# A change to a kernel

A Trainium2 kernel in Tile. Each change is traced through the code before it is run; then its result is given, and at the end why.

## The inputs

From the reference program:

~~~python
D_MODEL = 2048
BATCH = 1
SEQ = 256
DEPTH = 1
D_MIX = D_MODEL
GM_GROUPS = 8
GM_DIM = 128
GM_WIDTH = GM_GROUPS * GM_DIM
CHUNK = 128
NA_HEADS = 16
HEAD_DIM = 64
NA_WIDTH = NA_HEADS * HEAD_DIM
IN_WIDTH = 2 * GM_WIDTH + 3 * NA_WIDTH
GRID_W = 64
NA_ROWS = 8
NA_COLS = 16
N_KEYS = 128
N_EXPERTS = N_KEYS * N_KEYS
PEER_HEADS = 8
PEER_QDIM = 256
PEER_QHALF = PEER_QDIM // 2
PEER_TOPK = 16
PEER_CHUNK = 128
ALPHA = (2.0 * DEPTH) ** 0.25
BETA = (8.0 * DEPTH) ** -0.25
LN_EPS = 1e-5
kernel_name = "hymba_gmlp_natten_peer_deepnorm"
_first_inputs = setup_inputs
_narrow_inputs = setup_inputs
~~~

The reference program's inputs, by name, type and shape:

~~~text
x: float32 [1, 256, 2048]
w_in: float32 [1, 2048, 5120]
b_in: float32 [1, 5120]
v_norm_g: float32 [1, 1024]
v_norm_b: float32 [1, 1024]
w_spatial: float32 [1, 8, 128, 128]
b_spatial: float32 [1, 8, 128]
rpb: float32 [1, 16, 15, 31]
w_out: float32 [1, 2048, 2048]
b_out: float32 [1, 2048]
ln1_g: float32 [1, 2048]
ln1_b: float32 [1, 2048]
peer_wq: float32 [1, 2048, 2048]
peer_subkeys: float32 [1, 8, 2, 128, 128]
peer_u: float32 [1, 16384, 2048]
peer_v: float32 [1, 16384, 2048]
ln2_g: float32 [1, 2048]
ln2_b: float32 [1, 2048]
~~~

## The kernel

This version passes the check below. Parts that the changes do not touch are left out, as marked.

~~~python
from contextlib import ExitStack
import numpy as np
import concourse.bass as bass
import concourse.tile as tile
from concourse import mybir
from concourse._compat import with_exitstack
F32 = mybir.dt.float32
F32R = mybir.dt.float32r
I32 = mybir.dt.int32
U32 = mybir.dt.uint32
AF = mybir.ActivationFunctionType
OP = mybir.AluOpType
AX = mybir.AxisListType
P = 128
T = 256
D = 2048
KD = D // P
GRP = 8
NH = 16
HD = 64
PH = 8
TK = 16
NKEY = 128
ALPHA = 2.0 ** 0.25
EPS = 1e-5
LOW = -3.0e38
RAW_BUFS = 4
LOOK = 4
V_ORDER = list(range(64, 128)) + list(range(64))
HEAD = 3
KEPT = 8
class Unit:
    __slots__ = ("mm", "pre", "post", "early", "dest")
    def __init__(self, mm, pre=None, post=None, early=None, dest=None):
        self.mm, self.pre, self.post, self.early, self.dest = mm, pre, post, early, dest
@with_exitstack
def tile_encoder_block(ctx: ExitStack, tc: tile.TileContext, a, out):
    nc = tc.nc
    vec, act, pool, pe = nc.vector, nc.scalar, nc.gpsimd, nc.tensor
    const = ctx.enter_context(tc.tile_pool(name="const", bufs=1))
    xsp = ctx.enter_context(tc.tile_pool(name="xsp", bufs=1))
    rawp = ctx.enter_context(tc.tile_pool(name="rawp", bufs=RAW_BUFS))
    hlp = ctx.enter_context(tc.tile_pool(name="hlp", bufs=LOOK + 1))
    dram = ctx.enter_context(tc.tile_pool(name="dram", bufs=1, space=bass.MemoryType.DRAM))
    psp = ctx.enter_context(tc.tile_pool(name="psp", bufs=1, space=bass.MemoryType.PSUM))
    ctx.enter_context(tc.manual_schedule())
    def bank(i):
        return psp.tile([P, 512], F32, name=f"bank{i}", tag=f"bank{i}")
    def const_tile(shape, name, dt=F32):
        return const.tile(shape, dt, name=name, tag=name)
    def load_const(name, shape, src):
        t = const_tile(shape, name)
        pool.dma_start(t, src)
        return t
    def row_bcast(ap1d, n):
        return bass.AP(tensor=ap1d.tensor, offset=ap1d.offset, ap=[[0, P], [1, n]])
    loads, units = [], []
    def add_stream(src, us):
        assert len(us) == 2 * src.shape[0]
        for r in range(src.shape[0]):
            loads.append(src[r])
        units.extend(us)
    state = dict(split=0, mm=0, load=0)
    raws, HL = {}, {}
    lanes = {}
    posts = []
    def emit_load():
        r = state["load"]
        if r >= len(loads):
            return
        t = rawp.tile([P, 1024], F32, name="raw", tag="raw")
        nc.sync.dma_start(t, loads[r])
        raws[r] = t
        state["load"] += 1
    def emit_split():
        n = state["split"]
        if n >= len(units):
            return
        if units[n].early:
            units[n].early()
        r, h = divmod(n, 2)
        raw = raws[r][:, h * 512:(h + 1) * 512]
        if units[n].dest:
            H, L = units[n].dest()
        else:
            H = hlp.tile([P, 512], F32R, name="H", tag="H")
            L = hlp.tile([P, 512], F32R, name="L", tag="L")
        act.activation(H, raw, AF.Copy)
        vec.tensor_tensor(L, raw, H.bitcast(F32), op=OP.subtract)
        HL[n] = (H, L)
        state["split"] += 1
        if h == 1:
            del raws[r]
            emit_load()
    def step_lanes():
        for key in list(lanes):
            q = lanes[key]
            while q:
                try:
                    next(q[0])
                    break
                except StopIteration:
                    q.pop(0)
            if not q:
                del lanes[key]
    def add_bg(key, gen):
        lanes.setdefault(key, []).append(gen)
    def drain_lanes():
        while lanes:
            step_lanes()
    def flush_posts():
        now = posts[:]
        del posts[:]
        for f in now:
            f()
    def run_units(upto):
        while state["mm"] < upto:
            while state["split"] <= state["mm"] + LOOK and state["split"] < len(units):
                emit_split()
            n = state["mm"]
            u = units[n]
            if u.pre:
                u.pre()
            H, L = HL.pop(n)
            if u.mm:
                u.mm(H, L)
            flush_posts()
            if u.post:
                posts.append(u.post)
            state["mm"] += 1
            step_lanes()
    xs = {}
    def new_x():
        xs["H"] = xsp.tile([P, KD, T], F32R, name="xH", tag="xH")
        xs["L"] = xsp.tile([P, KD, T], F32R, name="xL", tag="xL")
    new_x()
    def stationary_units(bank_of, finish):
        st = {}
        us = []
        for j in range(4):
            def pre(j=j):
                if j == 0:
                    st["ps"] = bank_of()
            def mm(H, L, j=j):
                ps = st["ps"][:, :T]
                for i in range(4):
                    k = 4 * j + i
                    h, l = H[:, i * P:(i + 1) * P], L[:, i * P:(i + 1) * P]
                    pe.matmul(ps, lhsT=h, rhs=xs["H"][:, k, :], start=k == 0, stop=False)
                    pe.matmul(ps, lhsT=h, rhs=xs["L"][:, k, :], start=False, stop=False)
                    pe.matmul(ps, lhsT=l, rhs=xs["H"][:, k, :], start=False, stop=k == KD - 1)
            us.append(Unit(mm, pre=pre, post=(lambda: finish(st.pop("ps"))) if j == 3 else None))
        return us
    def moving_unit(sH, sL, dst, first, last, tbs=(0, 1)):
        def mm(H, L):
            for tb in tbs:
                h, l, ps = sH(tb), sL(tb), dst(tb)
                pe.matmul(ps, lhsT=h, rhs=H, start=first, stop=False)
                pe.matmul(ps, lhsT=l, rhs=H, start=False, stop=False)
                pe.matmul(ps, lhsT=h, rhs=L, start=False, stop=last)
        return mm
    pre_stack = ExitStack()
    prem = pre_stack.enter_context(tc.tile_pool(name="prem", bufs=1))
    mixH = prem.tile([P, KD, T], F32R, name="mixH")
    mixL = prem.tile([P, KD, T], F32R, name="mixL")
    res = prem.tile([P, 2, D], F32, name="res")
    q_stack = ExitStack()
    preq = q_stack.enter_context(tc.tile_pool(name="preq", bufs=1))
    qT = preq.tile([P, GRP, T], F32, name="qT")
    kT = preq.tile([P, GRP, T], F32, name="kT")
    val = preq.tile([P, 2, 1024], F32, name="val")
    vg = preq.tile([P, 2, 1024], F32, name="vg")
    uT = preq.tile([P, GRP, T], F32, name="uT")
    wsT = preq.tile([P, GRP, P], F32, name="wsT")
    bsb = preq.tile([P, GRP, P], F32, name="bsb")
    vng = preq.tile([P, 1024], F32, name="vng")
    vnb = preq.tile([P, 1024], F32, name="vnb")
    rr = {"n": 0}
    free_banks = [0, 1, 2, 7]
    def next_bank():
        i = free_banks[rr["n"] % 4]
        rr["n"] += 1
        return bank(i)
    def q_finish(b):
        def f(ps):
            vec.tensor_scalar(qT[:, b, :], ps[:, :T], binT[:, b:b + 1], HD ** -0.5, op0=OP.add, op1=OP.mult)
        return f
    def k_finish(b):
        def f(ps):
            vec.tensor_scalar(kT[:, b, :], ps[:, :T], binT[:, 8 + b:9 + b], None, op0=OP.add)
            if b == 0:
                add_bg("att1", pause(4))
            for h in range(2):
                add_bg("att%d" % h, attention(h, 2 * b + h))
        return f
    def u_finish(b):
        def f(ps):
            act.activation(uT[:, b, :], ps[:, :T], AF.Gelu, bias=binT[:, 16 + b:17 + b], scale=1.0)
        return f
    def moving_units(cg, dest, after):
        st = {}
        us = []
        def fin():
            for tb in range(2):
                vec.tensor_tensor(dest(tb), st[tb], st["b"], op=OP.add)
            if after:
                after()
        for k in range(KD):
            def pre(k=k):
                if k == 0:
                    st[0], st[1] = next_bank(), next_bank()
                    st["b"] = preq.tile([P, 512], F32, name="brow", tag="brow", bufs=1)
                    nc.sync.dma_start(st["b"], row_bcast(a["b_row"][cg], 512))
# ... lines 214 to 219 left out
    def ln_scale(st, n):
        mv = const.tile([P, 2], F32, name="mv", tag="mv", bufs=2)
        vec.bn_aggr(mv, st[:, :n, :])
        sd = const.tile([P, 1], F32, name="sd", tag="sd", bufs=2)
        act.activation(sd, mv[:, 1:2], AF.Sqrt, bias=epst, scale=1.0)
        rs = const.tile([P, 1], F32, name="rs", tag="rs", bufs=2)
        vec.reciprocal(rs, sd)
        return mv, rs
    att_stack = ExitStack()
    attp = att_stack.enter_context(tc.tile_pool(name="attp", bufs=2))
    biases = {}
    def load_bias(h):
        if h < NH and h not in biases:
            t = attp.tile([P, 2, T], F32, name="abias", tag="abias", bufs=3)
            nc.sync.dma_start(t, a["bias"][h])
            biases[h] = t
    def attention(lane, h):
# ... lines 237 to 245 left out
        s2 = attp.tile([P, 2, T], F32, name="s2", tag="s2")
        mx = attp.tile([P, 2], F32, name="mx", tag="mx")
        sm = attp.tile([P, 2], F32, name="sm", tag="sm")
# ... lines 249 to 251 left out
        nm = attp.tile([P, 2], F32, name="nm", tag="nm")
# ... lines 253 to 259 left out
        rc = attp.tile([P, 2], F32, name="rc", tag="rc")
# ... lines 261 to 269 left out
        pT = attp.tile([P, 2, T], F32, name="pT", tag="pT")
# ... lines 271 to 279 left out
        vec.tensor_tensor(mixL[o:o + HD, GRP + j, :], pv[o:o + HD, :T],
                          mixH[o:o + HD, GRP + j, :].bitcast(F32), op=OP.subtract)
    def pause(n):
        for _ in range(n):
            yield
    def v_norm():
        for tb in range(2):
# ... lines 287 to 289 left out
        mr = []
        for tb in range(2):
            st = const.tile([P, 2, 6], F32, name="bst", tag="bst", bufs=2)
# ... lines 293 to 296 left out
        for tb in range(2):
# ... lines 298 to 308 left out
    def spatial(g):
        ps = bank(5 + g % 2)
        for n in range(2):
            pe.matmul(ps[:, n * P:(n + 1) * P], lhsT=vg[:, n, g * P:(g + 1) * P], rhs=wsT[:, g, :],
                      start=True, stop=True)
        yield
        sv = attp.tile([P, 2, P], F32, name="sv", tag="sv")
        vec.tensor_tensor(sv, ps[:, :T].rearrange("p (n q) -> p n q", n=2),
                          bsb[:, None, g, :].to_broadcast([P, 2, P]), op=OP.add)
        mx = attp.tile([P, T], F32, name="mixraw", tag="mixraw")
        vec.tensor_tensor(mx, sv.rearrange("p n q -> p (n q)"), uT[:, g, :], op=OP.mult)
        yield
        act.activation(mixH[:, g, :], mx, AF.Copy)
        yield
        vec.tensor_tensor(mixL[:, g, :], mx, mixH[:, g, :].bitcast(F32), op=OP.subtract)
        yield
    mixps = {}
    def wout_units(dcs):
        us = []
        for k in range(KD):
            for dc in dcs:
                def pre(k=k, dc=dc):
                    if k == 0:
                        for tb in range(2):
                            mixps[tb, dc] = bank((0, 1, 2, 7, 3, 4, 5, 6)[dc * 2 + tb])
                us.append(Unit(
                    moving_unit(lambda tb, k=k: mixH[:, k, tb * P:(tb + 1) * P],
                                lambda tb, k=k: mixL[:, k, tb * P:(tb + 1) * P],
                                lambda tb, dc=dc: mixps[tb, dc], k == 0, k == KD - 1),
                    pre=pre, post=(lambda dc=dc: add_bg("mix", mix_done(dc))) if k == KD - 1 else None))
        return us
    def mix_done(dc):
        for tb in range(2):
            s = res[:, tb, dc * 512:(dc + 1) * 512]
            vec.tensor_tensor(s, mixps[tb, dc], s, op=OP.add)
            yield
            vec.bn_stats(x1st[tb][:, dc, :], s)
            yield
    x1st = {}
    scores = {}
    top = {}
    def wq_finish(b):
        def f(ps):
            qs = topp.tile([P, T], F32, name="qs", tag="qs", bufs=2)
            act.activation(qs, ps[:, :T], AF.Copy)
            def later():
                yield
                sp = bank(6)
                for tb in range(2):
                    pe.matmul(sp[:, tb * P:(tb + 1) * P], lhsT=qs[:, tb * P:(tb + 1) * P], rhs=subT[:, b, :],
                              start=True, stop=True)
                yield
                act.activation(scores["s"][:, :, b, :], sp[:, :T].rearrange("p (t n) -> p t n", t=2), AF.Copy)
                if b % 2 == 1:
                    for tb in range(2):
                        add_bg("topk", topk(tb, b // 2))
                if b == 15:
                    add_bg("topk", gates())
                yield
            add_bg("score", later())
        return f
    def topk(tb, h):
        tv = topp.tile([P, 2, TK], F32, name="tv", tag="tv", bufs=2)
        ti = topp.tile([P, 2, TK], U32, name="ti", tag="ti", bufs=2)
        tif = topp.tile([P, 2, TK], F32, name="tif", tag="tif", bufs=2)
        for p in range(2):
            s = scores["s"][:, tb, 2 * h + p, :]
            s2 = topp.tile([P, NKEY], F32, name="s2k", tag="s2k", bufs=2)
            vec.max(tv[:, p, 0:8], s)
            vec.max_index(ti[:, p, 0:8], tv[:, p, 0:8], s)
            vec.match_replace(out=s2, in_to_replace=tv[:, p, 0:8], in_values=s, imm_value=LOW)
            yield
            vec.max(tv[:, p, 8:16], s2)
            vec.max_index(ti[:, p, 8:16], tv[:, p, 8:16], s2)
            yield
        vec.tensor_copy(tif, ti)
        cand = topp.tile([P, TK, TK], F32, name="cand", tag="cand", bufs=2)
        vec.tensor_tensor(cand, tv[:, 0, :, None].to_broadcast([P, TK, TK]),
                          tv[:, 1, None, :].to_broadcast([P, TK, TK]), op=OP.add)
        yield
        cf = cand.rearrange("p a b -> p (a b)")
        cand2 = topp.tile([P, TK * TK], F32, name="cand2", tag="cand2", bufs=2)
        best = top["best"][:, tb, h, :]
        pos = topp.tile([P, TK], U32, name="pos", tag="pos", bufs=2)
        vec.max(best[:, 0:8], cf)
        vec.max_index(pos[:, 0:8], best[:, 0:8], cf)
        yield
        vec.match_replace(out=cand2, in_to_replace=best[:, 0:8], in_values=cf, imm_value=LOW)
        vec.max(best[:, 8:16], cand2)
        yield
        vec.max_index(pos[:, 8:16], best[:, 8:16], cand2)
        pp = topp.tile([P, 2, TK], U32, name="pp", tag="pp", bufs=2)
        vec.tensor_scalar(pp[:, 0, :], pos, 4, None, op0=OP.logical_shift_right)
        vec.tensor_scalar(pp[:, 1, :], pos, 15, None, op0=OP.bitwise_and)
        pf = topp.tile([P, 2, TK], F32, name="pf", tag="pf", bufs=2)
        vec.tensor_copy(pf, pp)
        yield
        for p in range(2):
            oh = topp.tile([P, TK, TK], F32, name="oh", tag="oh", bufs=2)
            vec.tensor_tensor(oh, pf[:, p, :, None].to_broadcast([P, TK, TK]),
                              iota[:, None, 0:TK].to_broadcast([P, TK, TK]), op=OP.is_equal)
            vec.tensor_tensor(oh, oh, tif[:, p, None, :].to_broadcast([P, TK, TK]), op=OP.mult)
            yield
            vec.tensor_reduce(top["i%d" % p][:, tb, h, :], oh, axis=AX.X, op=OP.add)
            yield
    def gates():
        for tb in range(2):
            b = top["best"][:, tb, :, :]
            e = topp.tile([P, PH, TK], F32, name="ge", tag="ge", bufs=2)
            vec.tensor_tensor(e, b, b[:, :, 0:1].to_broadcast([P, PH, TK]), op=OP.subtract)
            act.activation(e, e, AF.Exp)
            yield
            sm = topp.tile([P, PH], F32, name="gs", tag="gs", bufs=2)
            vec.tensor_reduce(sm, e, axis=AX.X, op=OP.add)
            vec.reciprocal(sm, sm)
            vec.tensor_tensor(b, e, sm[:, :, None].to_broadcast([P, PH, TK]), op=OP.mult)
            yield
        for n, src in (("i0", "i0"), ("i1", "i1"), ("g", "best")):
            ps = bank(7)
            for tb in range(2):
                pe.transpose(ps[:, tb * P:(tb + 1) * P], top[src][:, tb].rearrange("p h k -> p (h k)"), ident)
            yield
            act.activation(slot[n], ps[:, :T], AF.Copy)
            yield
        top["done"] = True
    S = {}
    done = dict(b=0, t=0)
    def s_ap(b):
        return S[b // 64][:, b % 64, :]
    def u_finish_block(b):
        def f(ps):
            nt = done["t"]
            if nt < T:
                act.activation(s_ap(b)[:, nt:], ps[:, nt:T], AF.Gelu)
            if nt:
                g = const.tile([P, T], F32, name="gel", tag="wk2")
                act.activation(g[:, :nt], ps[:, :nt], AF.Gelu)
                def gate():
                    vec.tensor_tensor(s_ap(b)[:, :nt], s_ap(b)[:, :nt], g[:, :nt], op=OP.mult)
                posts.append(gate)
            done["b"] += 1
        return f
    def token_group(tg):
        t0 = 4 * tg
        A = const.tile([P, 4, NKEY], F32, name="ohA", tag="wk0")
        B = const.tile([P, 4, NKEY], F32, name="ohB", tag="wk1")
        for i in range(4):
            vec.tensor_scalar(B[:, i, :], iota, slot["i1"][:, t0 + i:t0 + i + 1], slot["g"][:, t0 + i:t0 + i + 1],
                              op0=OP.is_equal, op1=OP.mult)
            if i % 2:
                yield
        vec.tensor_tensor(A, iota[:, None, :].to_broadcast([P, 4, NKEY]),
                          slot["i0"][:, t0:t0 + 4, None].to_broadcast([P, 4, NKEY]), op=OP.is_equal)
        yield
        yield
        ps = bank(2 + tg % 2)
        for i in range(4):
            pe.matmul(ps[:, i * P:(i + 1) * P], lhsT=A[:, i, :], rhs=B[:, i, :], start=True, stop=True)
        yield
        nb = done["b"]
        done["t"] = t0 + 4
        for sidx in range(2):
            lo, hi = 64 * sidx, 64 * sidx + 64
            src = ps.rearrange("p (t b) -> p b t", t=4)
            m = min(max(nb, lo), hi)
            if m > lo:
                d = S[sidx][:, 0:m - lo, t0:t0 + 4]
                vec.tensor_tensor(d, d, src[:, lo:m, :], op=OP.mult)
            if m < hi:
                act.activation(S[sidx][:, m - lo:64, t0:t0 + 4], src[:, m:hi, :], AF.Copy)
    W = {}
    def w_split(key, b, n, keep):
        def f():
            assert done["t"] == T and done["b"] > b
            w = (fin["keep"]("W%d" % n, [P, 2, T]) if keep
                 else const.tile([P, 2, T], F32R, name="w", tag="wk%d" % (n % 3)))
            wh, wl = w[:, 0, :], w[:, 1, :]
            act.activation(wh, s_ap(b), AF.Copy)
            vec.tensor_tensor(wl, s_ap(b), wh.bitcast(F32), op=OP.subtract)
            W[key] = (wh, wl)
        return f
    yps = {}
    def v_units(dcs, held=0):
        us = []
        for n, b in enumerate(V_ORDER):
            keep = n >= NKEY - held
            for dc in dcs:
                def pre(n=n, dc=dc):
                    if n == 0:
                        for tb in range(2):
                            yps[tb, dc] = bank((4, 5, 6, 7, 0, 1, 2, 3)[dc * 2 + tb])
                def mm(H, L, n=n, dc=dc, key=(dcs[0], b), keep=keep):
                    def part(tbs, last):
                        moving_unit(lambda tb: W[key][0][:, tb * P:(tb + 1) * P],
                                    lambda tb: W[key][1][:, tb * P:(tb + 1) * P],
                                    lambda tb: yps[tb, dc], n == 0, last, tbs)(H, L)
                    if keep:
                        part((0,), n == NKEY - 1)
                        fin["rest"].append(lambda: part((1,), n == NKEY - 1))
                    else:
                        part((0, 1), n == NKEY - 1)
                us.append(Unit(
                    mm, pre=pre, early=w_split((dcs[0], b), b, n + (NKEY if dcs[0] else 0), keep) if dc == dcs[0] else None,
                    dest=(lambda n=n: (fin["keep"]("H%d" % n, [P, 512]), fin["keep"]("L%d" % n, [P, 512]))) if keep else None,
                    post=(lambda dc=dc: fin["y"](dc)) if n == NKEY - 1 else None))
        return us
    def interleave(blocks):
        us = [u for js in zip(*blocks[:HEAD]) for u in js]
        return us + [u for b in blocks[HEAD:] for u in b]
    def x_units(j):
        r = []
        for i in range(2):
            s = slice(4 * j + 2 * i, 4 * j + 2 * i + 2)
            r.append(Unit(None, dest=lambda s=s: [xs[q][:, s, :].rearrange("p k t -> p (k t)") for q in "HL"]))
        return r
    us = []
    for cg in range(2):
        us += moving_units(cg, lambda tb, cg=cg: vg[:, tb, cg * 512:(cg + 1) * 512],
                           (lambda: add_bg("vnorm", v_norm())) if cg == 1 else None)
    for j in range(4):
        add_stream(a["xT"][j:j + 1], x_units(j))
        add_stream(a["wv"][2 * j:2 * j + 2], us[4 * j:4 * j + 4])
    add_stream(a["wv"][8:], us[16:])
    add_stream(a["wu"], [u for b in range(8) for u in stationary_units(next_bank, u_finish(b))])
    add_stream(a["wval"], [u for cg in range(2)
                           for u in moving_units(2 + cg, lambda tb, cg=cg: val[:, tb, cg * 512:(cg + 1) * 512], None)])
    add_stream(a["wqk"], [u for b in range(8) for fin in (q_finish(b), k_finish(b))
                          for u in stationary_units(next_bank, fin)])
    n_in = len(units)
    add_stream(a["wout01"], wout_units([0, 1]))
    for dc in (2, 3):
        add_stream(a["wout%d" % dc], wout_units([dc]))
    n_w1 = len(units)
    add_stream(a["wq"], interleave([stationary_units(lambda b=b: bank((4, 3, 5)[b % 3]), wq_finish(b)) for b in range(16)]))
    n_wq = len(units)
    add_stream(a["ut"], [u for b in range(NKEY) for u in stationary_units(lambda b=b: bank(b % 2), u_finish_block(b))])
    n_u = len(units)
    fin = {"rest": []}
    add_stream(a["pv0"], v_units([0, 1, 2]))
    n_v0 = len(units)
    add_stream(a["pv1"], v_units([3], held=KEPT))
    n_v1 = len(units)
    for _ in range(RAW_BUFS):
        emit_load()
    ident = const_tile([P, P], "ident")
    iota = const_tile([P, P], "iota")
    dif = preq.tile([P, P], I32, name="dif", tag="dif")
    pool.iota(dif, pattern=[[1, P]], base=0, channel_multiplier=-1)
    pool.iota(iota, pattern=[[1, P]], base=0, channel_multiplier=0, allow_small_or_imprecise_dtypes=True)
    vec.tensor_scalar(ident, dif, 0.0, None, op0=OP.is_equal)
    epst = const_tile([P, 1], "epst")
    vec.memset(epst, EPS)
    binT = load_const("binT", [P, 24], a["b_inT"])
    g1T = load_const("g1T", [P, KD], a["ln1_gT"])
    b1T = load_const("b1T", [P, KD], a["ln1_bT"])
    def prepare():
        yield from pause(10)
        nc.sync.dma_start(vng, row_bcast(a["vn_g"], 1024))
        yield from pause(6)
        nc.sync.dma_start(vnb, row_bcast(a["vn_b"], 1024))
        yield from pause(6)
        nc.sync.dma_start(wsT, a["w_sT"])
        yield from pause(6)
        nc.sync.dma_start(bsb.rearrange("p g q -> p (g q)"), row_bcast(a["b_s"], GRP * P))
        yield from pause(12)
        for tb in range(2):
# ... lines 575 to 578 left out
        for c in range(4):
            s = slice(c * 512, (c + 1) * 512)
            br = preq.tile([P, 512], F32, name="brow2", tag="brow2", bufs=1)
# ... lines 582 to 588 left out
    for tb in range(2):
        x1st[tb] = const.tile([P, 4, 6], F32, name="x1st%d" % tb, tag="x1st%d" % tb)
    run_units(n_in + 16)
    drain_lanes()
    att_stack.close()
    q_stack.close()
    lnp_stack = ExitStack()
    lnp = lnp_stack.enter_context(tc.tile_pool(name="lnp", bufs=1))
    run_units(n_w1 - 4)
    warm = const.tile([P, 1], F32, name="warm", tag="warm")
    act.activation(warm, epst, AF.Sqrt)
    run_units(n_w1)
    flush_posts()
    drain_lanes()
    new_x()
    x1d = dram.tile([P, 2, D], F32, name="x1d")
    mr = [ln_scale(x1st[tb], 4) for tb in range(2)]
    nm = const.tile([P, 1], F32, name="nm1", tag="nm1")
    vec.scalar_tensor_tensor(nm, mr[0][0][:, 0:1], -1.0, mr[0][1], op0=OP.mult, op1=OP.mult)
    def ln1_norm(c):
        s = slice(c * 512, (c + 1) * 512)
        act.activation(res[:, 0, s], res[:, 0, s], AF.Identity, bias=nm, scale=mr[0][1])
        vec.tensor_scalar(res[:, 1, s], res[:, 1, s], mr[1][0][:, 0:1], mr[1][1], op0=OP.subtract, op1=OP.mult)
    def ln1_split(c):
        x1 = lnp.tile([P, 4, T], F32, name="x1", tag="x1", bufs=2)
        for h in range(2):
            ps = bank((0, 1, 2, 7)[(2 * c + h) % 4])
            for i in range(2):
                k = 4 * c + 2 * h + i
                for tb in range(2):
                    pe.transpose(ps[:, i * T + tb * P:i * T + (tb + 1) * P], res[:, tb, k * P:(k + 1) * P], ident)
            for i in range(2):
                k = 4 * c + 2 * h + i
                if i:
                    vec.tensor_scalar(x1[:, 2 * h + i, :], ps[:, i * T:(i + 1) * T], g1T[:, k:k + 1], b1T[:, k:k + 1],
                                      op0=OP.mult, op1=OP.add)
                else:
                    act.activation(x1[:, 2 * h + i, :], ps[:, i * T:(i + 1) * T], AF.Identity, bias=b1T[:, k:k + 1],
                                   scale=g1T[:, k:k + 1])
        for h in range(2):
            s, d = slice(2 * h, 2 * h + 2), slice(4 * c + 2 * h, 4 * c + 2 * h + 2)
            act.activation(xs["H"][:, d, :], x1[:, s, :], AF.Copy)
            vec.tensor_tensor(xs["L"][:, d, :], x1[:, s, :], xs["H"][:, d, :].bitcast(F32), op=OP.subtract)
    ln1_norm(0)
    for c in range(4):
# ... lines 634 to 636 left out
        if c:
            run_units(n_w1 + HEAD * c)
    pool.dma_start(x1d, res)
    lnp_stack.close()
    pre_stack.close()
    s0_stack = ExitStack()
    s0p = s0_stack.enter_context(tc.tile_pool(name="s0p", bufs=1))
    S[0] = s0p.tile([P, 64, T], F32, name="S0")
    top_stack = ExitStack()
    topp = top_stack.enter_context(tc.tile_pool(name="topp", bufs=1))
    slot = {n: const.tile([P, T], F32, name="slot_" + n, tag="slot_" + n) for n in ("i0", "i1", "g")}
    scores["s"] = topp.tile([P, 2, 16, NKEY], F32, name="scores")
    subT = topp.tile([P, 16, NKEY], F32, name="subT")
    pool.dma_start(subT, a["subT"])
    for n in ("best", "i0", "i1"):
        top[n] = topp.tile([P, 2, PH, TK], F32, name="top_" + n)
    run_units(n_wq)
    while "done" not in top:
        run_units(state["mm"] + 1)
    top_stack.close()
    s1p_stack = ExitStack()
    s1p = s1p_stack.enter_context(tc.tile_pool(name="s1p", bufs=1))
    S[1] = s1p.tile([P, 64, T], F32, name="S1")
    for tg in range(T // 4):
        add_bg("tok", token_group(tg))
    run_units(n_u)
    flush_posts()
    flush_posts()
    drain_lanes()
    gb1 = xsp.tile([P, 2, D], F32, name="gb1", tag="xH")
    x1b = xsp.tile([P, 2, D], F32, name="x1b", tag="xL")
# ... lines 668 to 670 left out
    for tb in range(2):
        for c in range(4):
            s = slice(c * 512, (c + 1) * 512)
            pool.tensor_tensor(x1b[:, tb, s], x1b[:, tb, s], gb1[:, 0, s], op=OP.mult)
            pool.tensor_tensor(x1b[:, tb, s], x1b[:, tb, s], gb1[:, 1, s], op=OP.add)
    y_st = {tb: const.tile([P, 4, 6], F32, name="yst%d" % tb, tag="x1st%d" % tb) for tb in range(2)}
    ys = {}
    def y_done(dc, tb):
        y = ys["y"]
        s = slice(dc * 512, (dc + 1) * 512)
        vec.scalar_tensor_tensor(y[:, tb, s], x1b[:, tb, s], ALPHA, yps[tb, dc], op0=OP.mult, op1=OP.add)
        yield
        vec.bn_stats(y_st[tb][:, dc, :], y[:, tb, s])
        yield
    def y_both(dc):
        if not ys:
            ys["y"] = xsp.tile([P, 2, D], F32, name="y", tag="xH")
        if dc < 3:
            for tb in range(2):
                add_bg("y", y_done(dc, tb))
# ... lines 691 to 694 left out
    endp = end_stack.enter_context(tc.tile_pool(name="endp", bufs=1))
    fin["keep"] = lambda name, shape: endp.tile(shape, F32R, name=name, tag=name)
    g2r = endp.tile([P, D], F32, name="g2r")
    b2r = endp.tile([P, D], F32, name="b2r")
# ... lines 699 to 706 left out
    for tb in range(2):
# ... lines 708 to 710 left out
        for _ in y_done(3, tb):
            pass
        mv, rs = ln_scale(y_st[tb], 4)
        nm = const.tile([P, 1], F32, name="nm2", tag="nm2", bufs=2)
# ... lines 715 to 735 left out
    def stream(u):
        return f(u.reshape(-1, 2, P, 512).transpose(0, 2, 1, 3)).reshape(-1, P, 1024)
    def blocks(w, interleaved=False):
        n = w.shape[1] // P
        u = w.reshape(4, 4, P, n, P).transpose(3, 0, 2, 1, 4).reshape(n, 4, P, 512)
        if interleaved:
            head = u[:HEAD].transpose(1, 0, 2, 3).reshape(-1, P, 512)
            u = np.concatenate([head, u[HEAD:].reshape(-1, P, 512)])
        return stream(u)
    def columns(w):
        return w.reshape(KD, P, -1, 512).transpose(2, 0, 1, 3)
# ... lines 747 to 762 left out
    bias = i["rpb"][0][:, ro, np.clip(co, 0, 30)]
# ... lines 764 to 778 left out
def kernel(**inputs):
    import concourse.bacc as bacc
    from concourse.bass_utils import run_bass_kernel_spmd
    arrays = _layout({k: np.asarray(v) for k, v in inputs.items()})
    nc = bacc.Bacc("TRN2", target_bir_lowering=False, num_devices=1)
    a = {n: nc.dram_tensor("in_" + n, v.shape, mybir.dt.from_np(v.dtype), kind="ExternalInput").ap()
         for n, v in arrays.items()}
    out = nc.dram_tensor("out_y", (T, D), F32, kind="ExternalOutput").ap()
    with tile.TileContext(nc) as tc:
        tile_encoder_block(tc, a, out)
    r = run_bass_kernel_spmd(nc, [{"in_" + n: v for n, v in arrays.items()}], core_ids=[0])
    return r.results[0]["out_y"].reshape(1, T, D)
~~~

## The check

Each version is built for the chip and then run in the instruction-level simulator with its race detector on. The run must end, and the outputs must be finite and agree with the reference within bounds. A version can fail by a data race, a semaphore race, a deadlock, NaN or inf, wrong values, a read of memory that it has not written, or a refusal by the build. The simulator fills memory that was never written with NaN and refuses most reads of bytes that still belong to an earlier tile. Tile gives a tile its slot at its first write; tiles of one tag take their slots in the order in which the code first writes them, while other ready work may be reordered; a deadlock over slots is found when the kernel is built.

## Change 1, to the kernel above

~~~diff
--- before.py
+++ after.py
@@ -7,6 +7,7 @@
 F32 = mybir.dt.float32
 F32R = mybir.dt.float32r
 I32 = mybir.dt.int32
+BF16 = mybir.dt.bfloat16
 U32 = mybir.dt.uint32
 AF = mybir.ActivationFunctionType
 OP = mybir.AluOpType
@@ -24,13 +25,17 @@
 ALPHA = 2.0 ** 0.25
 EPS = 1e-5
 LOW = -3.0e38
-RAW_BUFS = 4
-LOOK = 4
+RAW_BUFS = 5
+LOOK = 3
 V_ORDER = list(range(64, 128)) + list(range(64))
 HEAD = 3
 KEPT = 8
+KEPT1 = 6
+VEC_PER_UNIT = 0.72
+SPLIT = 4
+VEC_EVERY = 8
 class Unit:
-    __slots__ = ("mm", "pre", "post", "early", "dest")
+    __slots__ = ("mm", "pre", "post", "early", "dest", "src")
     def __init__(self, mm, pre=None, post=None, early=None, dest=None):
         self.mm, self.pre, self.post, self.early, self.dest = mm, pre, post, early, dest
 @with_exitstack
@@ -55,8 +60,11 @@
     def row_bcast(ap1d, n):
         return bass.AP(tensor=ap1d.tensor, offset=ap1d.offset, ap=[[0, P], [1, n]])
     loads, units = [], []
+    fin = {"rest": [], "rest1": []}
     def add_stream(src, us):
         assert len(us) == 2 * src.shape[0]
+        for i, u in enumerate(us):
+            u.src = (len(loads) + i // 2, i % 2)
         for r in range(src.shape[0]):
             loads.append(src[r])
         units.extend(us)
@@ -68,9 +76,12 @@
         r = state["load"]
         if r >= len(loads):
             return
-        t = rawp.tile([P, 1024], F32, name="raw", tag="raw")
-        nc.sync.dma_start(t, loads[r])
-        raws[r] = t
+        raws[r] = [rawp.tile([P, 1024], F32, name="raw", tag="raw"), 2]
+        if r >= 2:
+            nc.sync.dma_start(raws[r][0], loads[r])
+        elif r == 1:
+            for q, h in ((0, 0), (1, 0), (1, 1), (0, 1)):
+                nc.sync.dma_start(raws[q][0][:, h * 512:(h + 1) * 512], loads[q][:, h * 512:(h + 1) * 512])
         state["load"] += 1
     def emit_split():
         n = state["split"]
@@ -78,8 +89,8 @@
             return
         if units[n].early:
             units[n].early()
-        r, h = divmod(n, 2)
-        raw = raws[r][:, h * 512:(h + 1) * 512]
+        r, h = units[n].src
+        raw = raws[r][0][:, h * 512:(h + 1) * 512]
         if units[n].dest:
             H, L = units[n].dest()
         else:
@@ -89,15 +100,20 @@
         vec.tensor_tensor(L, raw, H.bitcast(F32), op=OP.subtract)
         HL[n] = (H, L)
         state["split"] += 1
-        if h == 1:
+        raws[r][1] -= 1
+        if raws[r][1] == 0:
             del raws[r]
             emit_load()
+    credit = {"v": 0.0}
     def step_lanes():
+        credit["v"] = min(credit["v"] + VEC_PER_UNIT, VEC_PER_UNIT)
         for key in list(lanes):
+            if key[:2] == "to" and credit["v"] <= -0.6:
+                continue
             q = lanes[key]
             while q:
                 try:
-                    next(q[0])
+                    credit["v"] -= next(q[0]) or 0.0
                     break
                 except StopIteration:
                     q.pop(0)
@@ -323,22 +339,32 @@
         vec.tensor_tensor(mixL[:, g, :], mx, mixH[:, g, :].bitcast(F32), op=OP.subtract)
         yield
     mixps = {}
-    def wout_units(dcs):
+    def wout_units(dcs, held=0):
         us = []
         for k in range(KD):
+            keep = k >= KD - held
             for dc in dcs:
                 def pre(k=k, dc=dc):
                     if k == 0:
                         for tb in range(2):
                             mixps[tb, dc] = bank((0, 1, 2, 7, 3, 4, 5, 6)[dc * 2 + tb])
+                def mm(H, L, k=k, dc=dc, keep=keep):
+                    def part(tbs):
+                        moving_unit(lambda tb: mixH[:, k, tb * P:(tb + 1) * P],
+                                    lambda tb: mixL[:, k, tb * P:(tb + 1) * P],
+                                    lambda tb: mixps[tb, dc], k == 0, k == KD - 1, tbs)(H, L)
+                    if keep:
+                        part((0,))
+                        fin["rest1"].append(lambda: part((1,)))
+                    else:
+                        part((0, 1))
                 us.append(Unit(
-                    moving_unit(lambda tb, k=k: mixH[:, k, tb * P:(tb + 1) * P],
-                                lambda tb, k=k: mixL[:, k, tb * P:(tb + 1) * P],
-                                lambda tb, dc=dc: mixps[tb, dc], k == 0, k == KD - 1),
-                    pre=pre, post=(lambda dc=dc: add_bg("mix", mix_done(dc))) if k == KD - 1 else None))
+                    mm, pre=pre,
+                    dest=(lambda k=k: [lnp.tile([P, 512], F32R, name="%s%d" % (q, k)) for q in ("wH", "wL")]) if keep else None,
+                    post=(lambda dc=dc: add_bg("mix", mix_done(dc))) if k == KD - 1 and not held else None))
         return us
-    def mix_done(dc):
-        for tb in range(2):
+    def mix_done(dc, tbs=(0, 1)):
+        for tb in tbs:
             s = res[:, tb, dc * 512:(dc + 1) * 512]
             vec.tensor_tensor(s, mixps[tb, dc], s, op=OP.add)
             yield
@@ -361,76 +387,78 @@
                 act.activation(scores["s"][:, :, b, :], sp[:, :T].rearrange("p (t n) -> p t n", t=2), AF.Copy)
                 if b % 2 == 1:
                     for tb in range(2):
-                        add_bg("topk", topk(tb, b // 2))
+                        add_bg("topk%d" % tb, topk(tb, b // 2))
                 if b == 15:
-                    add_bg("topk", gates())
+                    for tb in range(2):
+                        add_bg("topk%d" % tb, gates(tb))
                 yield
             add_bg("score", later())
         return f
     def topk(tb, h):
-        tv = topp.tile([P, 2, TK], F32, name="tv", tag="tv", bufs=2)
-        ti = topp.tile([P, 2, TK], U32, name="ti", tag="ti", bufs=2)
-        tif = topp.tile([P, 2, TK], F32, name="tif", tag="tif", bufs=2)
+        def tile_(shape, name, dt=F32):
+            return topp.tile(shape, dt, name=name, tag="%s%d" % (name, tb), bufs=1)
+        tv, ti, tif = tile_([P, 2, TK], "tv"), tile_([P, 2, TK], "ti", U32), tile_([P, 2, TK], "tif")
         for p in range(2):
             s = scores["s"][:, tb, 2 * h + p, :]
-            s2 = topp.tile([P, NKEY], F32, name="s2k", tag="s2k", bufs=2)
+            s2 = tile_([P, NKEY], "s2k")
             vec.max(tv[:, p, 0:8], s)
             vec.max_index(ti[:, p, 0:8], tv[:, p, 0:8], s)
             vec.match_replace(out=s2, in_to_replace=tv[:, p, 0:8], in_values=s, imm_value=LOW)
-            yield
+            yield 0.7
             vec.max(tv[:, p, 8:16], s2)
             vec.max_index(ti[:, p, 8:16], tv[:, p, 8:16], s2)
-            yield
+            yield 0.5
         vec.tensor_copy(tif, ti)
-        cand = topp.tile([P, TK, TK], F32, name="cand", tag="cand", bufs=2)
+        cand, cand2 = tile_([P, TK, TK], "cand"), tile_([P, TK * TK], "cand2")
         vec.tensor_tensor(cand, tv[:, 0, :, None].to_broadcast([P, TK, TK]),
                           tv[:, 1, None, :].to_broadcast([P, TK, TK]), op=OP.add)
-        yield
+        yield 0.45
         cf = cand.rearrange("p a b -> p (a b)")
-        cand2 = topp.tile([P, TK * TK], F32, name="cand2", tag="cand2", bufs=2)
         best = top["best"][:, tb, h, :]
-        pos = topp.tile([P, TK], U32, name="pos", tag="pos", bufs=2)
+        pos = tile_([P, TK], "pos", U32)
         vec.max(best[:, 0:8], cf)
         vec.max_index(pos[:, 0:8], best[:, 0:8], cf)
-        yield
+        yield 0.7
         vec.match_replace(out=cand2, in_to_replace=best[:, 0:8], in_values=cf, imm_value=LOW)
         vec.max(best[:, 8:16], cand2)
-        yield
+        yield 0.7
         vec.max_index(pos[:, 8:16], best[:, 8:16], cand2)
-        pp = topp.tile([P, 2, TK], U32, name="pp", tag="pp", bufs=2)
+        pp = tile_([P, 2, TK], "pp", U32)
         vec.tensor_scalar(pp[:, 0, :], pos, 4, None, op0=OP.logical_shift_right)
         vec.tensor_scalar(pp[:, 1, :], pos, 15, None, op0=OP.bitwise_and)
-        pf = topp.tile([P, 2, TK], F32, name="pf", tag="pf", bufs=2)
+        pf = tile_([P, 2, TK], "pf")
         vec.tensor_copy(pf, pp)
-        yield
+        yield 0.65
         for p in range(2):
-            oh = topp.tile([P, TK, TK], F32, name="oh", tag="oh", bufs=2)
+            oh = cand if p == 0 else cand2.rearrange("p (a b) -> p a b", b=TK)
             vec.tensor_tensor(oh, pf[:, p, :, None].to_broadcast([P, TK, TK]),
                               iota[:, None, 0:TK].to_broadcast([P, TK, TK]), op=OP.is_equal)
             vec.tensor_tensor(oh, oh, tif[:, p, None, :].to_broadcast([P, TK, TK]), op=OP.mult)
-            yield
+            yield 0.7
             vec.tensor_reduce(top["i%d" % p][:, tb, h, :], oh, axis=AX.X, op=OP.add)
-            yield
-    def gates():
-        for tb in range(2):
-            b = top["best"][:, tb, :, :]
-            e = topp.tile([P, PH, TK], F32, name="ge", tag="ge", bufs=2)
-            vec.tensor_tensor(e, b, b[:, :, 0:1].to_broadcast([P, PH, TK]), op=OP.subtract)
-            act.activation(e, e, AF.Exp)
-            yield
-            sm = topp.tile([P, PH], F32, name="gs", tag="gs", bufs=2)
-            vec.tensor_reduce(sm, e, axis=AX.X, op=OP.add)
-            vec.reciprocal(sm, sm)
-            vec.tensor_tensor(b, e, sm[:, :, None].to_broadcast([P, PH, TK]), op=OP.mult)
-            yield
-        for n, src in (("i0", "i0"), ("i1", "i1"), ("g", "best")):
-            ps = bank(7)
-            for tb in range(2):
-                pe.transpose(ps[:, tb * P:(tb + 1) * P], top[src][:, tb].rearrange("p h k -> p (h k)"), ident)
-            yield
-            act.activation(slot[n], ps[:, :T], AF.Copy)
-            yield
-        top["done"] = True
+            yield 0.35
+    def gates(tb):
+        b = top["best"][:, tb, :, :]
+        e = topp.tile([P, PH, TK], F32, name="ge", tag="ge", bufs=2)
+        vec.tensor_tensor(e, b, b[:, :, 0:1].to_broadcast([P, PH, TK]), op=OP.subtract)
+        act.activation(e, e, AF.Exp)
+        yield 0.2
+        sm = topp.tile([P, PH], F32, name="gs", tag="gs", bufs=2)
+        vec.tensor_reduce(sm, e, axis=AX.X, op=OP.add)
+        vec.reciprocal(sm, sm)
+        vec.tensor_tensor(b, e, sm[:, :, None].to_broadcast([P, PH, TK]), op=OP.mult)
+        yield 0.5
+        s = slice(tb * P, (tb + 1) * P)
+        for n, src in (("i0", "i0"), ("i1", "i1"), ("hi", "best")):
+            ps = bank(6 + tb)
+            pe.transpose(ps[:, :P], top[src][:, tb].rearrange("p h k -> p (h k)"), ident)
+            yield 0.0
+            act.activation(slot[n][:, s], ps[:, :P], AF.Copy)
+            if n == "hi":
+                yield 0.0
+                vec.tensor_tensor(slot["lo"][:, s], ps[:, :P], slot["hi"][:, s].bitcast(F32), op=OP.subtract)
+            yield 0.2
+        top["done"] = top.get("done", 0) + 1
     S = {}
     done = dict(b=0, t=0)
     def s_ap(b):
@@ -441,48 +469,69 @@
             if nt < T:
                 act.activation(s_ap(b)[:, nt:], ps[:, nt:T], AF.Gelu)
             if nt:
-                g = const.tile([P, T], F32, name="gel", tag="wk2")
-                act.activation(g[:, :nt], ps[:, :nt], AF.Gelu)
+                act.activation(ps[:, :nt], ps[:, :nt], AF.Gelu)
                 def gate():
-                    vec.tensor_tensor(s_ap(b)[:, :nt], s_ap(b)[:, :nt], g[:, :nt], op=OP.mult)
+                    vec.tensor_tensor(s_ap(b)[:, :nt], s_ap(b)[:, :nt], ps[:, :nt], op=OP.mult)
                 posts.append(gate)
             done["b"] += 1
         return f
-    def token_group(tg):
-        t0 = 4 * tg
-        A = const.tile([P, 4, NKEY], F32, name="ohA", tag="wk0")
-        B = const.tile([P, 4, NKEY], F32, name="ohB", tag="wk1")
-        for i in range(4):
-            vec.tensor_scalar(B[:, i, :], iota, slot["i1"][:, t0 + i:t0 + i + 1], slot["g"][:, t0 + i:t0 + i + 1],
-                              op0=OP.is_equal, op1=OP.mult)
-            if i % 2:
-                yield
-        vec.tensor_tensor(A, iota[:, None, :].to_broadcast([P, 4, NKEY]),
-                          slot["i0"][:, t0:t0 + 4, None].to_broadcast([P, 4, NKEY]), op=OP.is_equal)
-        yield
-        yield
-        ps = bank(2 + tg % 2)
-        for i in range(4):
-            pe.matmul(ps[:, i * P:(i + 1) * P], lhsT=A[:, i, :], rhs=B[:, i, :], start=True, stop=True)
-        yield
+    def token_pair(lane, t0):
+        def rows(n):
+            return slot[n][:, t0:t0 + 2, None].to_broadcast([P, 2, NKEY])
+        cols = iota[:, None, :].to_broadcast([P, 2, NKEY])
+        E = const.tile([P, 2, NKEY], BF16, name="ohE", tag="ohE%d" % lane)
+        A = const.tile([P, 2, NKEY], F32R, name="ohA", tag="wa%d" % lane)
+        B = const.tile([P, 2, 2, NKEY], F32R, name="ohB", tag="wb%d" % lane)
+        vec.tensor_tensor(E, cols, rows("i1"), op=OP.is_equal)
+        vec.tensor_tensor(A, cols, rows("i0"), op=OP.is_equal)
+        yield 0.9
+        if t0 // 2 % VEC_EVERY == 0:
+            for j, n in enumerate(("hi", "lo")):
+                g = slot[n] if n == "lo" else slot[n].bitcast(F32)
+                vec.tensor_tensor(B[:, :, j, :], E, g[:, t0:t0 + 2, None].to_broadcast([P, 2, NKEY]), op=OP.mult)
+                if j or t0 % 8 >= SPLIT:
+                    yield 0.0
+        else:
+            for i in range(2):
+                for j, n in enumerate(("hi", "lo")):
+                    g = slot[n] if n == "lo" else slot[n].bitcast(F32)
+                    act.activation(B[:, i, j, :], E[:, i, :], AF.Identity, scale=g[:, t0 + i:t0 + i + 1])
+                if i or t0 % 8 >= SPLIT:
+                    yield 0.0
+        ps = bank(2 + lane).rearrange("p (t j b) -> p t j b", t=2, j=2)
+        for i in range(2):
+            pe.matmul(ps[:, i].rearrange("p j b -> p (j b)"), lhsT=A[:, i, :],
+                      rhs=B[:, i].rearrange("p j b -> p (j b)"), start=True, stop=True)
+        yield 0.0
+        G = const.tile([P, 2, NKEY], F32, name="G", tag="wa%d" % lane)
+        act.activation(G, ps[:, :, 0, :], AF.Copy)
+        yield 0.0
+        vec.tensor_tensor(G, G, ps[:, :, 1, :], op=OP.add)
+        yield 0.35
+        while done["t"] != t0:
+            yield 0.0
         nb = done["b"]
-        done["t"] = t0 + 4
+        done["t"] = t0 + 2
+        src = G.rearrange("p t b -> p b t")
         for sidx in range(2):
             lo, hi = 64 * sidx, 64 * sidx + 64
-            src = ps.rearrange("p (t b) -> p b t", t=4)
             m = min(max(nb, lo), hi)
             if m > lo:
-                d = S[sidx][:, 0:m - lo, t0:t0 + 4]
+                d = S[sidx][:, 0:m - lo, t0:t0 + 2]
                 vec.tensor_tensor(d, d, src[:, lo:m, :], op=OP.mult)
             if m < hi:
-                act.activation(S[sidx][:, m - lo:64, t0:t0 + 4], src[:, m:hi, :], AF.Copy)
+                act.activation(S[sidx][:, m - lo:64, t0:t0 + 2], src[:, m:hi, :], AF.Copy)
     W = {}
     def w_split(key, b, n, keep):
         def f():
             assert done["t"] == T and done["b"] > b
-            w = (fin["keep"]("W%d" % n, [P, 2, T]) if keep
-                 else const.tile([P, 2, T], F32R, name="w", tag="wk%d" % (n % 3)))
-            wh, wl = w[:, 0, :], w[:, 1, :]
+            if keep:
+                wh, wl = [fin["keep"]("W%s%d" % (q, n), [P, T]) for q in "HL"]
+            elif n % 3 < 2:
+                w = const.tile([P, 2, T], F32R, name="w", tag="wb%d" % (n % 3))
+                wh, wl = w[:, 0, :], w[:, 1, :]
+            else:
+                wh, wl = [const.tile([P, T], F32R, name="w" + q, tag="wa%d" % i) for i, q in enumerate("HL")]
             act.activation(wh, s_ap(b), AF.Copy)
             vec.tensor_tensor(wl, s_ap(b), wh.bitcast(F32), op=OP.subtract)
             W[key] = (wh, wl)
@@ -528,6 +577,7 @@
     for j in range(4):
         add_stream(a["xT"][j:j + 1], x_units(j))
         add_stream(a["wv"][2 * j:2 * j + 2], us[4 * j:4 * j + 4])
+    units[1:4] = [units[2], units[3], units[1]]
     add_stream(a["wv"][8:], us[16:])
     add_stream(a["wu"], [u for b in range(8) for u in stationary_units(next_bank, u_finish(b))])
     add_stream(a["wval"], [u for cg in range(2)
@@ -537,13 +587,12 @@
     n_in = len(units)
     add_stream(a["wout01"], wout_units([0, 1]))
     for dc in (2, 3):
-        add_stream(a["wout%d" % dc], wout_units([dc]))
+        add_stream(a["wout%d" % dc], wout_units([dc], KEPT1 if dc == 3 else 0))
     n_w1 = len(units)
     add_stream(a["wq"], interleave([stationary_units(lambda b=b: bank((4, 3, 5)[b % 3]), wq_finish(b)) for b in range(16)]))
     n_wq = len(units)
     add_stream(a["ut"], [u for b in range(NKEY) for u in stationary_units(lambda b=b: bank(b % 2), u_finish_block(b))])
     n_u = len(units)
-    fin = {"rest": []}
     add_stream(a["pv0"], v_units([0, 1, 2]))
     n_v0 = len(units)
     add_stream(a["pv1"], v_units([3], held=KEPT))
@@ -551,7 +600,7 @@
     for _ in range(RAW_BUFS):
         emit_load()
     ident = const_tile([P, P], "ident")
-    iota = const_tile([P, P], "iota")
+    iota = const_tile([P, P], "iota", BF16)
     dif = preq.tile([P, P], I32, name="dif", tag="dif")
     pool.iota(dif, pattern=[[1, P]], base=0, channel_multiplier=-1)
     pool.iota(iota, pattern=[[1, P]], base=0, channel_multiplier=0, allow_small_or_imprecise_dtypes=True)
@@ -602,12 +651,21 @@
     drain_lanes()
     new_x()
     x1d = dram.tile([P, 2, D], F32, name="x1d")
-    mr = [ln_scale(x1st[tb], 4) for tb in range(2)]
+    for _ in mix_done(3, (0,)):
+        pass
+    mr = {0: ln_scale(x1st[0], 4)}
     nm = const.tile([P, 1], F32, name="nm1", tag="nm1")
     vec.scalar_tensor_tensor(nm, mr[0][0][:, 0:1], -1.0, mr[0][1], op0=OP.mult, op1=OP.mult)
+    for c in range(4):
+        s = slice(c * 512, (c + 1) * 512)
+        act.activation(res[:, 0, s], res[:, 0, s], AF.Identity, bias=nm, scale=mr[0][1])
+    for f in fin["rest1"]:
+        f()
+    for _ in mix_done(3, (1,)):
+        pass
+    mr[1] = ln_scale(x1st[1], 4)
     def ln1_norm(c):
         s = slice(c * 512, (c + 1) * 512)
-        act.activation(res[:, 0, s], res[:, 0, s], AF.Identity, bias=nm, scale=mr[0][1])
         vec.tensor_scalar(res[:, 1, s], res[:, 1, s], mr[1][0][:, 0:1], mr[1][1], op0=OP.subtract, op1=OP.mult)
     def ln1_split(c):
         x1 = lnp.tile([P, 4, T], F32, name="x1", tag="x1", bufs=2)
@@ -644,21 +702,23 @@
     S[0] = s0p.tile([P, 64, T], F32, name="S0")
     top_stack = ExitStack()
     topp = top_stack.enter_context(tc.tile_pool(name="topp", bufs=1))
-    slot = {n: const.tile([P, T], F32, name="slot_" + n, tag="slot_" + n) for n in ("i0", "i1", "g")}
+    slot = {n: const.tile([P, T], dt, name="slot_" + n, tag="slot_" + n)
+            for n, dt in (("i0", BF16), ("i1", BF16), ("hi", F32R), ("lo", F32))}
     scores["s"] = topp.tile([P, 2, 16, NKEY], F32, name="scores")
     subT = topp.tile([P, 16, NKEY], F32, name="subT")
     pool.dma_start(subT, a["subT"])
     for n in ("best", "i0", "i1"):
         top[n] = topp.tile([P, 2, PH, TK], F32, name="top_" + n)
     run_units(n_wq)
-    while "done" not in top:
+    while top.get("done", 0) < 2:
         run_units(state["mm"] + 1)
     top_stack.close()
     s1p_stack = ExitStack()
     s1p = s1p_stack.enter_context(tc.tile_pool(name="s1p", bufs=1))
     S[1] = s1p.tile([P, 64, T], F32, name="S1")
-    for tg in range(T // 4):
-        add_bg("tok", token_group(tg))
+    add_bg("tok1", pause(3))
+    for t in range(0, T, 2):
+        add_bg("tok%d" % (t // 2 % 2), token_pair(t // 2 % 2, t))
     run_units(n_u)
     flush_posts()
     flush_posts()
~~~

### Trace

1. The diff, hunk by hunk.
   - Constants: RAW_BUFS becomes 5 and LOOK becomes 3. BF16 and four tuning names are added, and `Unit` gains `src`.
   - `fin` moves to the top and gains "rest1". `add_stream` records (load, half).
   - Loads 0 and 1 arrive as four half-tile DMAs, and raw tiles are counted down from 2.
   - `step_lanes` gets a vector credit.
   - `wout_units` holds back token block 1 for k = 10..15 of dc 3, in lnp tiles wH/wL.
   - topk and gates run on one lane per tb, with tags per tb and banks 6 and 7.
   - `u_finish_block` applies Gelu in place in PSUM.
   - `token_pair` replaces `token_group`: tags ohE, wa, wb; banks 2 and 3. `w_split` uses the new tags.
   - units[1:4] are permuted, iota becomes BF16, slots become i0, i1, hi, lo, and LN1 is reordered.

2. Raw stream. Units 0..3 were x0a, x0b, wv0, wv1 and become x0a, wv0, wv1, x0b. wv0 and wv1 read xs k=0 and k=1, which x0a writes (slice 0:2). wv2 reads k=2 after x0b. Their `src` values are (0,0), (1,0), (1,1), (0,1), matching the data. `emit_load` at r=0 only creates the tile; r=1 writes both halves of both tiles before any split.
   Does load 5 stall, being issued before x0b reads raw 0? Raw 1 had both reads issued, so a slot is free. Even a wait on raw 0 would hold only the sync queue, and x0b needs no later DMA.

3. hlp holds 4 of each tag. Splits run to mm+3, so exactly 4 are live. Indices match.

4. Held wout units. dc 3 with k=10 is unit n_in+58. `run_units(n_in + 16)` splits only to n_in+18, so lnp exists before the `dest` lambda runs. Names wH10..wL15 are distinct, and top[n] already relies on the name as tag. For tb 1, k<10 runs in `part((0, 1))` and k=10..15 in rest1, with start false and stop at k=15. Bank 6 has no other group until the scores after unit 10 of wq, by which time `mix_done(3, (1,))` has read it. The closure keeps H, L and k per call.

5. LN1. `mix_done(3, (0,))` writes stats dc 3 before `ln_scale(x1st[0], 4)`; dc 0..2 came from drained lanes. Token block 1 follows the rest1 matmuls. mv and rs have two buffers and two tiles. `ln1_norm` now handles only tb 1, and tb 0 has been normalised exactly once.

6. topk reuse. `oh = cand` comes after `match_replace` read cf. cand2 is overwritten after `vec.max_index(pos[:, 8:16], best[:, 8:16], cand2)`. Each lane runs its generators in sequence, so single-buffered tags are first written after the earlier tile's last read is issued. gates(tb) is queued behind topk(tb, 7). It uses bank 6 for tb 0 near step 112, while scores end at step 66. The hi tile is read twice before the next use.

7. Operands. iota 0..127 and indices 0..127 are exact in BF16. `slot["hi"]` is the F32R rounding and `lo` the remainder. B multiplies each by 0 or 1 into F32R, and A is F32R too. The two results sit in separate columns (j=0,1) and are added in F32. Each matmul covers 256 columns, and two make one 2 KiB bank. The second start clears bits of the whole bank, but the first group is already complete, and the Trainium skill's PSUM page says that data is not cleared. The VectorE add has one PSUM input. The ScalarE scale is a [P,1] F32 pointer.

8. Gelu in place. `act.activation(ps[:, :nt], ps[:, :nt], AF.Gelu)` is a 4-byte PSUM write. `gate` reads ps one unit later. Bank b%2 gets a new tile at block b+2, whose first matmul is issued after that read, so Tile orders them. The last gate runs in the second `flush_posts()`.

9. Token order. Lane 0 takes t0=0,4,8.. and lane 1 takes 2,6,10... `while done["t"] != t0` serialises the scatter. S is multiplied for b<nb and copied for b>=nb; `u_finish_block` uses the same nt and done["b"]. Each (block, token) gets both factors once. G shares tag wa with A, and A's matmul is issued before G's first write.

10. Does `assert done["t"] == T and done["b"] > b` hold? With LOOK=3, `early` of unit n_u runs at mm = n_u-3, so steps through ut unit 508 count.
    - Topk: head 0 starts at wq step 16 with 12 steps and cost 7.0 per generator. Lane 0 never falls to the skip limit: 96 steps to 111, then 9 gate steps, ending near 121.
    - Lane 1 gets the rest of 0.72 per step, about 19 of credit or 34 steps. Its remaining 62 plus 9 steps end near 192, which is ut unit 128.
    - Pairs take 5 or 6 steps, 11 per two, so 32*11 = 352 per lane. First trips: lane 0 costs 0.9 at steps 0, 5, 11; lane 1 starts at 3, then 8, 14. Credit bottoms near -0.18, so nothing is skipped. At step 8 lane 1 needs done["t"]=2, set at step 5.
    - The last scatter falls at about step 355 of the 380 available. Done["b"] is far past 64. The margin is about 24 steps, so this closes without being wide.

11. Does a lane hang in `drain_lanes`? Credit rises by 0.72 per call and waiting lanes yield 0.0, so it ends.

12. Space with S0 and S1 live. S 131072, xsp 32768, raw 20480, hlp 16384: 200704 bytes, the same as before (+4096, -4096). Visible const: ident 512, iota 256, small tiles about 1152 (epst, binT, g1T, b1T, bst, mv, sd, rs, x1st, warm, nm1, nm2), slots 512+512+1024+1024 = 3072, ohE 1024, wa 2048, wb 4096. That is 12160.
    Correction: small tiles padded to 32 bytes are 32+96+64+64+128+64+64+64+192+32+32+64 = 896, so const is 11904 and the total 212608. The Trainium skill's SBUF page gives about 208 KiB, or 212992, leaving 384 bytes. The change adds 768. Const tiles in the omitted lines could matter but are not visible. The printed sum fits.

13. In the lnp phase: const 12K, xsp 32K, raw and hlp 36K, prem 48K, lnp 24K+8K, well under. Kept W tiles are two of 1 KiB instead of one of 2 KiB, equal. Tags wa and wb passed to `w_split` match sizes 1 KiB and 2 KiB, and their last token readers are issued before.

14. No fault was found. The riskiest new accesses are the first `w_split` writes into wb0, closed by the step count against the assertion, and the const growth, closed by 212608 bytes against about 208 KiB. The forecast is a pass, with a build refusal over space or the assertion as the main residual risk.

Verdict before the run: it passes the check (chance of passing: 77 in 100).

### Result

The version passed the check.

## Why change 1 passed

A near version deadlocked:

~~~text
DeadlockException: Deadlock detected!
Tile x1b_17288 (needed by I-17289, InstDMACopy from kernel.py::693) is waiting for a slot of tag 'xL' of pool 'xsp' (bufs=1); all of that tag's slots are held by xL_3911.
Tile qs_4966 (needed by I-4967, InstActivation from kernel.py::359) is waiting for a slot of tag 'qs' (without tag= or offset=, a tile's tag is its name) of pool 'topp' (bufs=2); all of that tag's slots are held by qs_4796, qs_4878.
Tile raw_4974 (needed by I-4975, InstDMACopy from kernel.py::74) is waiting for a slot of tag 'raw' (without tag= or offset=, a tile's tag is its name) of pool 'rawp' (bufs=4); all of that tag's slots are held by raw_4808, raw_4845, raw_4888, raw_4931.
[cut]
~~~

From that version to this one (the hunks that bear on the fault; 12 others are left out):

~~~diff
--- before.py
+++ after.py
@@ -26,12 +26,15 @@
 EPS = 1e-5
 LOW = -3.0e38
-RAW_BUFS = 4
-LOOK = 4
+RAW_BUFS = 5
+LOOK = 3
 V_ORDER = list(range(64, 128)) + list(range(64))
 HEAD = 3
 KEPT = 8
-VEC_PER_UNIT = 0.66
+KEPT1 = 6
+VEC_PER_UNIT = 0.72
+SPLIT = 4
+VEC_EVERY = 8
 class Unit:
-    __slots__ = ("mm", "pre", "post", "early", "dest")
+    __slots__ = ("mm", "pre", "post", "early", "dest", "src")
     def __init__(self, mm, pre=None, post=None, early=None, dest=None):
         self.mm, self.pre, self.post, self.early, self.dest = mm, pre, post, early, dest
@@ -99,6 +109,6 @@
         credit["v"] = min(credit["v"] + VEC_PER_UNIT, VEC_PER_UNIT)
         for key in list(lanes):
-            if credit["v"] <= -0.6:
-                break
+            if key[:2] == "to" and credit["v"] <= -0.6:
+                continue
             q = lanes[key]
             while q:
~~~

The tightest point is the slot handover of `qs`. It has `bufs=2`, and `wq_finish` writes a new one each time a block of wq ends. A slot comes free only after the score matmul in `later()`, which the "score" lane must issue in time.

With HEAD = 3, the first three `qs` are written at wq steps 10, 11 and 12, and the first matmul is issued at step 11. After that a block comes every 4 steps and a `later()` takes 3.

The guard is `if key[:2] == "to" and credit["v"] <= -0.6: continue`. It skips only the topk and tok lanes, so "score" advances on every unit.

The near version had `if credit["v"] <= -0.6: break`, which stopped every lane behind that point. An emptied "score" lane is deleted and re-added behind topk0 and topk1. Their generators cost 7.0 each, two per 8 units, or 1.75 a unit against a VEC_PER_UNIT of 0.66.

The matmul that frees a `qs` was therefore left until after the third `qs` write. Being later in the code is not enough for a deadlock. Likely it stood behind TensorE matmuls whose splits were queued on ScalarE behind that write, which closes the cycle. The message names that wait: `qs_4966`, with the slots held by `qs_4796` and `qs_4878`. The raw and xL waits are likely consequences. The rule comes from the message and from Tile's slots at first write. That version was refused while building, so nothing reached a chip.

The trace in hindsight. Recounting gives the same figures: 4 live hlp tiles, 12 steps and 7.0 per topk generator, 352 steps per token lane, and 212608 bytes.

The trace did miss the real risk. It never follows `qs`, and of the "score" lane it gives only where the scores begin and end (steps 4 and 6). Step 10 tests the skip for topk and token lanes only, and step 11 asks only whether `drain_lanes` ends. Step 14 therefore names other places as the riskiest. The forecast rested on sound but incomplete reasons.

The pass settles the doubts about the space margin in step 12 and the assertion in step 10. Step 12 had rested partly on const tiles in left-out lines.

To carry over. When background generators are throttled by a budget, check for each lane that frees a rotating tile whether the throttle can skip it. Count its steps against the writes that need the slot, including where the lane is re-added in the dict.
